# Moving one quad in four of the dense-gate right-hand rows from the Vector engine to GpSimd, with new semaphore counts and a new spread of the remaining quads through the ranking code

A Trainium2 kernel in raw Bass, reviewed for correctness before it was run.

## The reference

~~~python
import math
import jax, jax.numpy as jnp
from jax import lax
import numpy as np
D_MODEL = 1024
BATCH = 1
SEQ = 128
DEPTH = 1
DEC_BATCH = 1
DEC_SEQ = 512
PAST_LEN = 128
GRID_W = 64
N_DIFF_HEADS = 4
DIFF_HEAD_DIM = 64
ATT_WIDTH = N_DIFF_HEADS * 2 * DIFF_HEAD_DIM
N_FOURIER_GROUPS = 4
FOURIER_GROUP_DIM = 128
FOURIER_WIDTH = N_FOURIER_GROUPS * FOURIER_GROUP_DIM
MIX_WIDTH = ATT_WIDTH + FOURIER_WIDTH
IN_WIDTH = 3 * ATT_WIDTH + FOURIER_WIDTH
ROPE_BASE = 10000.0
Q_BLOCK = 128
N_PEER_HEADS = 8
PEER_KEY_DIM = 256
N_KEYS = 128
N_EXPERTS = N_KEYS * N_KEYS
PEER_TOPK = 16
TOKEN_BLOCK = 128
EPS = 1e-6
kernel_name = "hybrid_diffattn_fnet_peer_dit_step"
def rmsnorm(x, g):
    x32 = x.astype(jnp.float32)
    y = x32 * lax.rsqrt(jnp.mean(x32 * x32, axis=-1, keepdims=True) + EPS)
    return y.astype(x.dtype) * g
def modulation(cond, w_mod, b_mod):
    m = jax.nn.silu(cond) @ w_mod + b_mod
    return jnp.split(m[..., None, :], 6, axis=-1)
def axial_rope(n_tok):
    rows = n_tok // GRID_W
    row = jnp.repeat(jnp.arange(rows), GRID_W).astype(jnp.float32)
    col = jnp.tile(jnp.arange(GRID_W), rows).astype(jnp.float32)
    nf = DIFF_HEAD_DIM // 4
    inv = ROPE_BASE ** (-jnp.arange(nf, dtype=jnp.float32) / nf)
    ar = row[:, None] * inv
    ac = col[:, None] * inv
    ang = jnp.concatenate([ar, ar, ac, ac], axis=-1)
    return jnp.cos(ang)[:, None, None, :], jnp.sin(ang)[:, None, None, :]
def apply_rope(x, cos, sin):
    a, b, c, d = jnp.split(x, 4, axis=-1)
    rot = jnp.concatenate([-b, a, -d, c], axis=-1)
    return (x.astype(jnp.float32) * cos + rot.astype(jnp.float32) * sin).astype(x.dtype)
def split_in(h, w_in):
    B, S, _ = h.shape
    z = h @ w_in
    q = z[..., :ATT_WIDTH].reshape(B, S, N_DIFF_HEADS, 2, DIFF_HEAD_DIM)
    k = z[..., ATT_WIDTH:2 * ATT_WIDTH].reshape(B, S, N_DIFF_HEADS, 2, DIFF_HEAD_DIM)
    v = z[..., 2 * ATT_WIDTH:3 * ATT_WIDTH].reshape(B, S, N_DIFF_HEADS, 2 * DIFF_HEAD_DIM)
    f = z[..., 3 * ATT_WIDTH:]
    return q, k, v, f
def diff_lambda(lq1, lk1, lq2, lk2, lam_init):
    return (jnp.exp(jnp.sum((lq1 * lk1).astype(jnp.float32)))
            - jnp.exp(jnp.sum((lq2 * lk2).astype(jnp.float32))) + lam_init)
def diff_attention(q, k, v, lam):
    B, Sq, H, _, d = q.shape
    nb = Sq // Q_BLOCK
    scale = d ** -0.5
    qb = q.reshape(B, nb, Q_BLOCK, H, 2, d).swapaxes(0, 1)
    def block(qblk):
        s = jnp.einsum('bqhmd,bkhmd->mbhqk', qblk, k).astype(jnp.float32) * scale
        p = jax.nn.softmax(s, axis=-1)
        w = p[0] - lam * p[1]
        return jnp.einsum('bhqk,bkhe->bqhe', w.astype(v.dtype), v)
    o = lax.map(block, qb)
    return o.swapaxes(0, 1).reshape(B, Sq, H, 2 * d)
def fourier_mix(f, w_f):
    B, S, _ = f.shape
    fg = f.reshape(B, S, N_FOURIER_GROUPS, FOURIER_GROUP_DIM).astype(jnp.float32)
    spec = jnp.fft.fft2(fg, axes=(1, 3), norm='ortho').real.astype(f.dtype)
    return jnp.einsum('bsgc,gce->bsge', spec, w_f).reshape(B, S, FOURIER_WIDTH)
def mixer_merge(att, four, subln_g, lam_init, w_out):
    B, S = att.shape[:2]
    a = rmsnorm(att, subln_g) * (1.0 - lam_init)
    m = jnp.concatenate([a.reshape(B, S, ATT_WIDTH), four], axis=-1)
    return m @ w_out
def peer(h, w_query, sub_keys, expert_u, expert_v):
    B, S, D = h.shape
    T = B * S
    hf = h.reshape(T, D)
    q = (hf @ w_query).reshape(T, N_PEER_HEADS, 2, PEER_KEY_DIM // 2)
    s = jnp.einsum('thpk,hpnk->thpn', q, sub_keys)
    s1, i1 = lax.top_k(s[:, :, 0], PEER_TOPK)
    s2, i2 = lax.top_k(s[:, :, 1], PEER_TOPK)
    cand = (s1[..., :, None] + s2[..., None, :]).reshape(T, N_PEER_HEADS, PEER_TOPK * PEER_TOPK)
    cand_idx = (i1[..., :, None] * N_KEYS + i2[..., None, :]).reshape(T, N_PEER_HEADS, PEER_TOPK * PEER_TOPK)
    top_s, pos = lax.top_k(cand, PEER_TOPK)
    idx = jnp.take_along_axis(cand_idx, pos, axis=-1)
    g = jax.nn.softmax(top_s.astype(jnp.float32), axis=-1).astype(h.dtype)
    nb = T // TOKEN_BLOCK
    nk = N_PEER_HEADS * PEER_TOPK
    hb = hf.reshape(nb, TOKEN_BLOCK, D)
    ib = idx.reshape(nb, TOKEN_BLOCK, nk)
    gb = g.reshape(nb, TOKEN_BLOCK, nk)
    def block(args):
        hx, ix, gx = args
        a = jax.nn.gelu(jnp.einsum('tkd,td->tk', expert_u[ix], hx), approximate=False)
        return jnp.einsum('tk,tkd->td', gx * a, expert_v[ix])
    out = lax.map(block, (hb, ib, gb))
    return out.reshape(B, S, D)
def setup_inputs(seed: int = 0) -> dict:
    key = jax.random.key(seed)
    ks = jax.random.split(key, 24)
    f32 = jnp.float32
    nrm = lambda k, shp, sc: jax.random.normal(k, shp, f32) * sc
    D = D_MODEL
    cshape = (DEC_BATCH, DEPTH, PAST_LEN, N_DIFF_HEADS, 2 * DIFF_HEAD_DIM)
    return {
        "x_prompt": nrm(ks[0], (BATCH, SEQ, D), 1.0),
        "x_sample": nrm(ks[1], (DEC_BATCH, DEC_SEQ, D), 1.0),
        "cache_k": nrm(ks[2], cshape, 1.0),
        "cache_v": nrm(ks[3], cshape, 1.0),
        "c": nrm(ks[4], (DEC_BATCH, D), 1.0),
        "c_ctx": nrm(ks[5], (D,), 1.0),
        "w_mod": nrm(ks[6], (DEPTH, D, 6 * D), D ** -0.5),
        "b_mod": nrm(ks[7], (DEPTH, 6 * D), 0.01),
        "norm1_g": 1.0 + nrm(ks[8], (DEPTH, D), 0.05),
        "w_in": nrm(ks[9], (DEPTH, D, IN_WIDTH), D ** -0.5),
        "lam_q1": nrm(ks[10], (DEPTH, DIFF_HEAD_DIM), 0.1),
        "lam_k1": nrm(ks[11], (DEPTH, DIFF_HEAD_DIM), 0.1),
        "lam_q2": nrm(ks[12], (DEPTH, DIFF_HEAD_DIM), 0.1),
        "lam_k2": nrm(ks[13], (DEPTH, DIFF_HEAD_DIM), 0.1),
        "subln_g": 1.0 + nrm(ks[14], (DEPTH, 2 * DIFF_HEAD_DIM), 0.05),
        "w_fourier": nrm(ks[15], (DEPTH, N_FOURIER_GROUPS, FOURIER_GROUP_DIM, FOURIER_GROUP_DIM), FOURIER_GROUP_DIM ** -0.5),
        "w_out": nrm(ks[16], (DEPTH, MIX_WIDTH, D), MIX_WIDTH ** -0.5),
        "norm2_g": 1.0 + nrm(ks[17], (DEPTH, D), 0.05),
        "w_query": nrm(ks[18], (DEPTH, D, N_PEER_HEADS * PEER_KEY_DIM), D ** -0.5),
        "sub_keys": nrm(ks[19], (DEPTH, N_PEER_HEADS, 2, N_KEYS, PEER_KEY_DIM // 2), (PEER_KEY_DIM // 2) ** -0.5),
        "expert_u": nrm(ks[20], (DEPTH, N_EXPERTS, D), D ** -0.5),
        "expert_v": nrm(ks[21], (DEPTH, N_EXPERTS, D), 0.5),
        "final_g": 1.0 + nrm(ks[22], (D,), 0.05),
    }
def reference(x_prompt, x_sample, cache_k, cache_v, c, c_ctx, w_mod, b_mod, norm1_g, w_in,
              lam_q1, lam_k1, lam_q2, lam_k2, subln_g, w_fourier, w_out, norm2_g,
              w_query, sub_keys, expert_u, expert_v, final_g):
    B, S, _ = x_prompt.shape
    Bd, Sd, _ = x_sample.shape
    P = cache_k.shape[2]
    cos, sin = axial_rope(Sd)
    xp, xs = x_prompt, x_sample
    new_k, new_v = [], []
    for l in range(DEPTH):
        lam_init = 0.8 - 0.6 * math.exp(-0.3 * l)
        lam = diff_lambda(lam_q1[l], lam_k1[l], lam_q2[l], lam_k2[l], lam_init)
        sh1, sc1, g1, sh2, sc2, g2 = modulation(c_ctx, w_mod[l], b_mod[l])
        h = rmsnorm(xp, norm1_g[l]) * (1 + sc1) + sh1
        q, k, v, f = split_in(h, w_in[l])
        att = diff_attention(q, k, v, lam)
        four = fourier_mix(f, w_fourier[l])
        xp = xp + g1 * mixer_merge(att, four, subln_g[l], lam_init, w_out[l])
        h2 = rmsnorm(xp, norm2_g[l]) * (1 + sc2) + sh2
        xp = xp + g2 * peer(h2, w_query[l], sub_keys[l], expert_u[l], expert_v[l])
        new_k.append(k.reshape(B, S, N_DIFF_HEADS, 2 * DIFF_HEAD_DIM))
        new_v.append(v)
        sh1, sc1, g1, sh2, sc2, g2 = modulation(c, w_mod[l], b_mod[l])
        h = rmsnorm(xs, norm1_g[l]) * (1 + sc1) + sh1
        q, k, v, f = split_in(h, w_in[l])
        q = apply_rope(q, cos, sin)
        k = apply_rope(k, cos, sin)
        ck = cache_k[:, l].reshape(Bd, P, N_DIFF_HEADS, 2, DIFF_HEAD_DIM)
        k_all = jnp.concatenate([ck, k], axis=1)
        v_all = jnp.concatenate([cache_v[:, l], v], axis=1)
        att = diff_attention(q, k_all, v_all, lam)
        four = fourier_mix(f, w_fourier[l])
        xs = xs + g1 * mixer_merge(att, four, subln_g[l], lam_init, w_out[l])
        h2 = rmsnorm(xs, norm2_g[l]) * (1 + sc2) + sh2
        xs = xs + g2 * peer(h2, w_query[l], sub_keys[l], expert_u[l], expert_v[l])
    y_prompt = rmsnorm(xp, final_g)
    y_sample = rmsnorm(xs, final_g)
    state_k = jnp.stack(new_k, axis=1)
    state_v = jnp.stack(new_v, axis=1)
    return (y_prompt, y_sample, state_k, state_v)
_drawn_inputs = setup_inputs
def setup_inputs(seed=0):
    import zlib
    import numpy as np
    out = dict(_drawn_inputs(seed))
    spreads = {}
    factors = {'lam_q1': 5.712}
    for name, (base, spread) in spreads.items():
        noise = np.random.default_rng([zlib.crc32(name.encode()), seed]).standard_normal(out[name].shape)
        drawn = base * np.exp(spread * noise) if base else spread * noise
        out[name] = __import__('jax').numpy.asarray(drawn.astype(out[name].dtype))
    for name, factor in factors.items():
        out[name] = (out[name] * factor).astype(out[name].dtype)
    return out
~~~

## The kernel before

This version passed the check below.

Parts that the change does not touch are left out, as marked.

~~~python
import math
from contextlib import ExitStack
import numpy as np
import concourse.bass as bass
from concourse import mybir
ds = bass.ds
P = 128
D = 1024
KD = D // P
NBLK = 5
NSMP = 4
H = 4
DH = 64
NC = 512
HC = NC // 2
MOD_CH = 12
MOD_FIRST = 6
IN_CH = 4
OUT_CH = 2
KEYS_S = 640
PH = 8
TOPK = 16
NCAND = 80
NKEY = 128
SLOTS = PH * TOPK
LAM_INIT = 0.8 - 0.6 * math.exp(-0.3 * 0)
EPS = 1e-6
NEG = -3.0e38
WRING = 3
NB1 = NKEY
NDEN = 3
TD = NDEN * P
PAIRS = NB1 // 2
SPARSE = (4, 0)
RPB = 4
RR = 8
SEG = NB1 // 4
ORDER = (1, 2, 3, 4, 0)
FIN = (4, 0, 1, 2, 3)
QUAD = 4
QUADS = P // QUAD
HALFQ = QUADS // 2
LR, RR1 = 4, 4
def mods_ahead(ci):
    return [MOD_FIRST + 2 * (ci - 1) + w for w in range(2)]
def chunk_order():
    order = [("mod", j) for j in range(MOD_FIRST)]
    for ci in range(IN_CH):
        order += [("mod", j) for j in mods_ahead(ci)] if ci else []
        order.append(("in", ci))
    return {name: i for i, name in enumerate(order)}
def _phase1_jobs():
    jobs = [(("mod", j), "act") for j in range(MOD_FIRST)]
    jobs.append((("keyT", "cache"), "act"))
    jobs += [(("hT", b, half), "dve") for b in range(NBLK) for half in range(2)]
    for ci, (c, turned) in enumerate((("k", None), ("q", "k"), ("v", "q"), ("f", None))):
        if ci:
            jobs += [(("mod", j), "act") for j in mods_ahead(ci)]
        for b in range(NBLK):
            jobs.append((("z", c, b), "dve" if c in ("k", "q") and b else "act"))
            if b and c in ("k", "q"):
                jobs.append((("headT", c, b - 1), "act"))
            if b == 0 and turned:
                jobs.append((("headT", turned, NBLK - 1), "act"))
    jobs += [(("fold", 0), "act"), (("fold", 1), "dve")]
    units = [(s, g) for s in range(2) for g in range(4)]
    for i, u in enumerate(units):
        jobs += [(("fcos",) + u, "act"), (("fsin",) + u, "dve")]
# ... lines 69 to 96 left out
def program(nc, xall, condT, w_mod, b_mod, norm1_g, w_in, lam4, subln_g, w_fourier, w_out, norm2_g,
# ... lines 98 to 100 left out
    ALU, ACT, AX = mybir.AluOpType, mybir.ActivationFunctionType, mybir.AxisListType
    B1, B2 = Banks(_phase1_jobs(), 8), Banks(_phase2_jobs(), 4)
    ctx = ExitStack()
    with ctx:
        def sb(name, shape, dt=f32):
            return ctx.enter_context(nc.sbuf_tensor(name, shape, dt))
        def sem(name):
            return ctx.enter_context(nc.semaphore(name))
# ... lines 109 to 117 left out
        ss4 = sb("ss4", [P, 2, H])
        iota = sb("iota", [P, NKEY])
        places = sb("places", [P, TOPK], bf16)
        idx = sb("idx", [P, 2, SLOTS], u32)
# ... lines 122 to 125 left out
        gsum = sb("gsum", [P, 2, PH])
        rhs_more = sb("rhs_more", [P, QUAD, NKEY])
        XO, G2O, MO, BO, WO, CO = 0, 5120, 7168, 13312, 18432, 35840
        ARENA = 51200
        with ExitStack() as over:
            def laid(name, shape, dt):
                return over.enter_context(nc.sbuf_tensor(name, shape, dt))
# ... lines 133 to 138 left out
        with nc.sbuf_tensor("arena_w", [P, ARENA - WO], f32) as arena_w:
# ... lines 140 to 142 left out
        X = cutout(XO, 5120).rearrange("p (b d) -> p b d", b=NBLK)
# ... lines 144 to 152 left out
        M = cutout(MO, 6144).rearrange("p (c w d) -> p c w d", c=2, w=3)
# ... lines 154 to 159 left out
        gbuf = cutout(WO, NKEY * P).rearrange("p (i t) -> p i t", i=NKEY)
        lhs1 = [cutout(lo + w * 512, 512).rearrange("p (t n) -> p t n", t=QUAD)
                for lo in (WO + 16384, MO + 5120) for w in range(2)]
        rhs1 = [cutout(CO + 14336 + w * 512, 512).rearrange("p (t n) -> p t n", t=QUAD) for w in range(2)] + [rhs_more[:, :, :],
                cutout(XO + 1280, 512).rearrange("p (t n) -> p t n", t=QUAD)]
        onehot = cutout(XO, 1024).bitcast(bf16).rearrange("p (s j) -> p s j", j=TOPK)
        cand = cutout(XO + 2048, 2 * NCAND).rearrange("p (h n) -> p h n", h=2)
# ... lines 167 to 175 left out
        identb, onesb, downb = [cutout(XO + 1024 + 64 * i, 64).bitcast(bf16) for i in range(3)]
        selT = cutout(XO + 3584, 512).rearrange("p (r w t) -> p r w t", r=2, w=2)
        sel1 = cutout(XO + 4096, 128).bitcast(bf16).rearrange("p (r n) -> p r n", r=2)
        best = cutout(XO + 4352, 256).rearrange("p (h w j) -> p h w j", h=PH, w=2)
# ... lines 180 to 185 left out
        XF = cutout(MO, 5120).rearrange("p (b d) -> p b d", b=NBLK)
# ... lines 187 to 211 left out
        V = creg[:, 5632:8704].rearrange("p (b n) -> p b n", b=6)
# ... lines 213 to 217 left out
        F = creg[:, 9984:12544].rearrange("p (b n) -> p b n", b=NBLK)
# ... lines 219 to 223 left out
        x1_d = nc.dram_tensor("x1_scratch", (NBLK * P, D), f32, kind="Internal").ap()
        gates_d = nc.dram_tensor("gates_scratch", (NB1, P, TD), f32, kind="Internal").ap()
        h2_d = nc.dram_tensor("h2_scratch", (P, D), f32, kind="Internal").ap()
        ps = ctx.enter_context(nc.psum_tensor("ps", [P, 8, NC], f32))
        s_x = sem("s_x"); s_cond = sem("s_cond"); s_const = sem("s_const"); s_bmod = sem("s_bmod")
        s_gbc = sem("s_gbc"); s_kc = sem("s_kc"); s_vc = sem("s_vc"); s_rope = sem("s_rope")
        s_dft = sem("s_dft"); s_wq = sem("s_wq"); s_keys = sem("s_keys"); s_fing = sem("s_fing")
        s_chunk = [sem(f"s_chunk{i}") for i in range(WRING)]
        s_chunk_used = sem("s_chunk_used")
        s_xr = [sem(f"s_xr{b}") for b in range(NBLK)]
        s_out = sem("s_out")
        s_set = sem("s_set"); s_exps = sem("s_exps"); s_sil = sem("s_sil")
        s_lamsum = sem("s_lamsum"); s_lamexp = sem("s_lamexp"); s_lam = sem("s_lam")
        s_fill1 = sem("s_fill1"); s_hthi = sem("s_hthi"); s_whi = sem("s_whi"); s_wlo = sem("s_wlo"); s_wused = sem("s_wused"); s_act1 = sem("s_act1"); s_dve1 = sem("s_dve1")
        s_rows = sem("s_rows"); s_bc = sem("s_bc")
        s_sq1 = sem("s_sq1"); s_var1 = sem("s_var1"); s_rstd1 = sem("s_rstd1"); s_h1 = sem("s_h1"); s_mod2 = sem("s_mod2")
        s_scores = sem("s_scores"); s_amax = sem("s_amax"); s_exp = sem("s_exp"); s_w = sem("s_w")
        s_wT = sem("s_wT"); s_wTc = sem("s_wTc"); s_pv = sem("s_pv"); s_praw = sem("s_praw"); s_asq = sem("s_asq"); s_avar = sem("s_avar")
        s_arstd = sem("s_arstd"); s_att = sem("s_att"); s_attT = sem("s_attT"); s_mix = sem("s_mix")
        s_fill2 = sem("s_fill2"); s_act2 = sem("s_act2"); s_dve2 = sem("s_dve2")
        s_x1 = sem("s_x1"); s_sq2 = sem("s_sq2"); s_var2 = sem("s_var2"); s_rstd2 = sem("s_rstd2"); s_h2 = sem("s_h2")
        s_top = sem("s_top"); s_gexp = sem("s_gexp"); s_idx = sem("s_idx"); s_gate = sem("s_gate")
        s_staged = sem("s_staged"); s_ix = sem("s_ix")
        s_spill = sem("s_spill"); s_xf = sem("s_xf"); s_wq7 = sem("s_wq7")
        s_selT = sem("s_selT"); s_selfill = sem("s_selfill"); s_diff = sem("s_diff"); s_dsq = sem("s_dsq"); s_lhs1 = sem("s_lhs1"); s_rhs1 = sem("s_rhs1")
        s_gq = sem("s_gq"); s_gev = sem("s_gev"); s_gout = [sem(f"s_gout{i}") for i in range(2)]
        s_hThi = sem("s_hThi"); s_hTlo = sem("s_hTlo"); s_acc0 = sem("s_acc0")
        s_uin = [sem(f"s_uin{i}") for i in range(2)]
        s_vin = [sem(f"s_vin{i}") for i in range(2)]
        s_gin = [sem(f"s_gin{i}") for i in range(2)]
        s_uhi = sem("s_uhi"); s_ulo = sem("s_ulo"); s_vhi = sem("s_vhi"); s_vlo = sem("s_vlo")
        s_a = sem("s_a"); s_ge = sem("s_ge"); s_c = sem("s_c"); s_chi = sem("s_chi"); s_clo = sem("s_clo")
        s_v = sem("s_v"); s_h2out = sem("s_h2out"); s_h2in = sem("s_h2in")
        s_row = [sem(f"s_row{i}") for i in range(RR)]
        s_used = sem("s_used"); s_gelu = sem("s_gelu"); s_coef = sem("s_coef")
        s_x2 = sem("s_x2"); s_sq3 = sem("s_sq3"); s_var3 = sem("s_var3"); s_rstd3 = sem("s_rstd3"); s_y = sem("s_y")
        s_step = sem("s_step"); s_setp = sem("s_setp")
        CHUNK = chunk_order()
        DFT_C = MOD_CH + IN_CH
        OUT_C = DFT_C + 1
        CHUNKS = OUT_C + OUT_CH
        IN_ORDER = {"k": 0, "q": 1, "v": 2, "f": 3}
        IN_COL = {"q": 0, "k": 1, "v": 2, "f": 3}
        w_mod_v = w_mod.rearrange("(k p) n -> p k n", p=P)
        w_in_v = w_in.rearrange("(k p) n -> p k n", p=P)
        w_out_v = w_out.rearrange("(k p) n -> p k n", p=P)
        dftS = chunk[:, DFT_C % WRING].rearrange("p (m s) n -> p m s n", m=2)
        w_query_v = w_query.rearrange("(k p) n -> p k n", p=P)
        UNITS = [(b, h) for b in range(NBLK) for h in range(H)]
        block = ctx.enter_context(nc.Block())
        @block.sync
        def _(sp):
            for i in range(CHUNKS):
# ... lines 277 to 280 left out
                if i < DFT_C:
                    kind, at = list(CHUNK)[i]
                    c = at if kind == "mod" else [IN_COL[x] for x in ("k", "q", "v", "f")][at]
                    src = (w_mod_v if kind == "mod" else w_in_v)[:, :, c * NC:(c + 1) * NC]
                elif i == DFT_C:
# ... lines 286 to 315 left out
            sp.dma_start(h2_d, H2[4]).then_inc(s_h2out, 16)
            for b in range(1, NDEN + 1):
                for half in range(2):
                    sp.wait_ge(s_gev, QUADS * (b - 1) + QUADS // 2 * (half + 1))
                    t0 = half * (P // 2)
                    sp.dma_start(gates_d[:, :, (b - 1) * P + t0:(b - 1) * P + t0 + P // 2].rearrange("i p t -> p i t"),
# ... lines 322 to 325 left out
            for half in range(2):
                sp.wait_ge(s_gout[half], 16 * NDEN)
            for j in range(2):
                load_v(j, j)
                load_gates(j, j)
            sp.wait_ge(s_hTlo, 1)
            sp.wait_ge(s_gev, QUADS * NDEN)
            for n in range(2, 4):
                sp.wait_ge(s_ulo, n - 1)
# ... lines 335 to 362 left out
        def _(pool):
            pool.iota(iota[:, :], pattern=[[1, NKEY]], base=0, channel_multiplier=0,
                      allow_small_or_imprecise_dtypes=True).then_inc(s_setp, 1)
            pool.memset(powe[:, :], -0.5).then_inc(s_setp, 1)
            pool.wait_ge(s_setp, 2)
            def spread_mod(j):
                pool.wait_ge(s_rows, j + 1)
                part, half = j // 2, j % 2
                for q in range(4):
# ... lines 372 to 375 left out
                    else:
                        dst = G2[:, c, cols] if part == 5 else M[:, c, {2: G1, 3: SH2, 4: SC2}[part], cols]
                    pool.partition_broadcast(dst, rows[32 * q:32 * q + 1, j % 2, :], P).then_inc(s_bc, 1)
            for j in range(4):
                spread_mod(j)
            pool.wait_ge(s_bc, 16)
            pool.wait_ge(s_var1, 1)
            pool.tensor_tensor(rstd[:, :], ss[:, :], powe[:, 0:NBLK], ALU.pow).then_inc(s_rstd1, 1)
            pool.wait_ge(s_rstd1, 1)
            for j in range(4, MOD_CH):
                spread_mod(j)
            pool.wait_ge(s_bc, 4 * MOD_CH)
            for b in range(NBLK):
                pool.wait_ge(s_avar, b + 1)
                pool.tensor_tensor(ss4[:, 1, :], ss4[:, 0, :], powe[:, 0:H], ALU.pow).then_inc(s_arstd, 1)
            for b in range(NBLK):
                pool.wait_ge(s_var2, b + 1)
                pool.tensor_tensor(rstd[:, b:b + 1], ss[:, b:b + 1], powe[:, 0:1], ALU.pow).then_inc(s_rstd2, 1)
            def stage_rows(k, i, g, count):
                at = (2 * i + g) * RR
                src = idx[:, k, at:at + RR] if isinstance(i, int) else idx[:, k, ds(at, RR)]
                pool.tensor_copy(idxn[:, g, :], src).then_inc(s_ix, 1)
                pool.wait_ge(s_ix, 2 * i + g + count + 1)
                pool.sem_inc(s_staged, 1)
            def fetch(table, i, g, count, row, first):
                if not first and row % 2 == 0:
                    pool.wait_ge(s_used, ((2 * i + g + count) * RR + row) - RR + 2)
                    pool.sem_inc(s_staged, 1)
                pool.indirect_dma_start(
                    out=rowr[row], out_offset=None, in_=table,
                    in_offset=bass.IndirectOffsetOnAxis(ap=idxn[:, g, row:row + 1], axis=0)
                ).then_inc(s_row[row], 16)
            def sixteen(table, k, i, count, first=False):
                for g in range(2):
                    stage_rows(k, i, g, count)
                    for row in range(RR):
                        fetch(table, i, g, count, row, first and g == 0)
            pool.wait_ge(s_idx, 1)
            pool.wait_ge(s_fill2, B2.total)
            for half in range(2):
                pool.wait_ge(s_gout[half], 16 * NDEN)
            sixteen(expert_u, 0, 0, 0, True)
            with pool.Fori(1, SLOTS // 16) as i:
                sixteen(expert_u, 0, i, 0)
            pool.wait_ge(s_idx, 2)
            for n, (table, k) in enumerate(((expert_u, 1), (expert_v, 0), (expert_v, 1))):
                with pool.Fori(0, SLOTS // 16) as i:
                    sixteen(table, k, i, (n + 1) * SLOTS // RR)
            for n, b in enumerate(FIN):
                pool.wait_ge(s_var3, n + 1)
                pool.tensor_tensor(rstd[:, b:b + 1], ss[:, b:b + 1], powe[:, 0:1], ALU.pow).then_inc(s_rstd3, 1)
        @block.scalar
        def _(act):
            act.dma_start(cond[:, :, :], condT).then_inc(s_cond, 16)
            act.dma_start(bmod, b_mod).then_inc(s_bmod, 16)
            act.dma_start(ident[:, :], ident_d).then_inc(s_const, 16)
            act.dma_start(lamv[:, :, :], lam4.unsqueeze(0).broadcast_to([P, 4, DH])).then_inc(s_const, 16)
            act.dma_start(gsub[:, :], subln_g.unsqueeze(1)).then_inc(s_const, 16)
            act.dma_start(gbc[:, 0, :], norm1_g.unsqueeze(0).broadcast_to([P, D])).then_inc(s_gbc, 16)
            act.dma_start(gbc[:, 1, :], norm2_g.unsqueeze(0).broadcast_to([P, D])).then_inc(s_gbc, 16)
            act.dma_start(ktc, cache_k).then_inc(s_kc, 16)
            act.wait_ge(s_cond, 16)
# ... lines 438 to 486 left out
            for ci, c in enumerate(("k", "q")):
                if ci:
                    between(1)
                for b in range(NBLK):
# ... lines 491 to 498 left out
                    else:
                        dst = kT if c == "k" else qT
                        at = (b - 1) * P if c == "q" or b == 1 else b * P
                        heads_out(("headT", c, b - 1), dst[:, :, at:at + P])
                    if b == 0 and ci:
                        heads_out(("headT", "k", NBLK - 1), kT[:, :, 5 * P:6 * P])
# ... lines 505 to 557 left out
            def att_squares(b):
# ... lines 559 to 563 left out
                for h in range(H):
                    ins = act.activation(squares[:, h * P:(h + 1) * P], att[:, h * P:(h + 1) * P], ACT.Square,
                                         accum_out=ss4[:, 0, h:h + 1])
                ins.then_inc(s_asq, 1)
            def att_out(b):
                act.wait_ge(s_attT, b + 1)
# ... lines 570 to 595 left out
            def one_hot(q):
                act.wait_ge(s_diff, q + 1)
                if q >= LR:
                    act.wait_ge(s_gq, q - LR + 1)
                act.activation(lhs1[q % LR], ps[:, 6 + q % 2, :].rearrange("p (t n) -> p t n", t=QUAD),
                               ACT.Square).then_inc(s_dsq, 1)
                act.wait_ge(s_dsq, q + 1)
                act.activation(lhs1[q % LR], lhs1[q % LR], ACT.Relu, bias=1.0, scale=-1.0).then_inc(s_lhs1, 1)
            def dense_gates(b, p):
                q = (b - 1) * QUADS + p
                act.wait_ge(s_gq, q + 1)
                act.copy(gbuf[:, :, p * QUAD:(p + 1) * QUAD],
                         ps[:, 4 + q % 2, :].rearrange("p (t n) -> p n t", t=QUAD)).then_inc(s_gev, 1)
                if p + LR - 1 < QUADS:
                    one_hot(q + LR - 1)
            def query_out(b, g):
                act.copy(qTq, bank2("query", b, g).rearrange("p (g t) -> p g t", g=4)).then_inc(s_act2, 1)
            def sel_out(b):
                act.wait_ge(s_selfill, b)
                act.copy(selT[:, b % 2], ps[:, 6, 0:2 * P].rearrange("p (w t) -> p w t", w=2)).then_inc(s_selT, 1)
                for p in range(LR - 1):
                    one_hot((b - 1) * QUADS + p)
# ... lines 618 to 628 left out
            for n, b in enumerate(ORDER):
# ... lines 630 to 633 left out
                for p in range(QUADS):
# ... lines 635 to 644 left out
                    if bd >= 2 and p in (0, HALFQ):
                        act.wait_ge(s_gout[p // HALFQ], 16 * (bd - 1))
                    if bd == 1 and p == 0:
                        act.wait_ge(s_h2out, 16)
# ... lines 649 to 682 left out
        def _(dve):
            steps = [0]
            def link(ins):
                steps[0] += 1
                ins.then_inc(s_step, 1)
                dve.wait_ge(s_step, steps[0])
            dve.wait_ge(s_setp, 1)
# ... lines 690 to 720 left out
            def rope(c, b, count):
# ... lines 722 to 736 left out
                for w in range(2):
                    sw = sin[:, :, w, :].unsqueeze(1).broadcast_to([P, 8, 2, 16])
                    ins = dve.tensor_tensor(t1[:, :, :, w, :], zu[:, :, :, 1 - w, :], sw, ALU.mult)
                steps[0] += 1
                ins.then_inc(s_step, 1)
                dve.wait_ge(s_step, steps[0])
                dve.tensor_tensor(out, ropet[:, 0, :], ropet[:, 1, :], ALU.add).then_inc(s_dve1, 1)
# ... lines 744 to 749 left out
            for b in range(NBLK):
                for half in range(2):
                    dve.wait_ge(s_hthi, 2 * b + half + 1)
                    at = (slice(None), slice(4 * half, 4 * half + 4), slice(b * P, (b + 1) * P))
                    dve.tensor_tensor(HT_lo[at], ps[:, B1.pos[("hT", b, half)] % 8, :].rearrange("p (k t) -> p k t", k=4),
                                      HT_hi[at].bitcast(f32), ALU.subtract).then_inc(s_dve1, 1)
            weights_low(0)
            dve.wait_ge(s_rope, 32)
# ... lines 758 to 826 left out
                link(dve.scalar_tensor_tensor(out=H2[b], in0=X[:, b], scalar=rstd[:, b:b + 1],
                                              in1=M[:, c, SC2, :], op0=ALU.mult, op1=ALU.mult))
                dve.tensor_tensor(H2[b], H2[b], M[:, c, SH2, :], ALU.add).then_inc(s_h2, 1)
            dve.wait_ge(s_bc, 4 * MOD_CH)
            for b in range(NBLK):
                c = min(b, 1)
                dve.wait_ge(s_xr[b], 16)
                for half in range(2):
                    cols = slice(half * NC, (half + 1) * NC)
                    src = bank2("merge", b, half)
                    dve.tensor_tensor(H2[b][:, cols], src, M[:, c, G1, cols], ALU.mult).then_inc(s_dve2, 1)
                    dve.wait_ge(s_dve2, B2.emptied(B2.pos[("merge", b, half)])[1])
                    dve.tensor_tensor(X[:, b, cols], X[:, b, cols], H2[b][:, cols], ALU.add).then_inc(s_x1, 1)
                if b:
                    make_h2(b - 1)
            make_h2(NBLK - 1)
            def note(ins):
                steps[0] += 1
                ins.then_inc(s_step, 1)
                return steps[0]
            quads = [0]
            def gate_quads(b, count):
                for _ in range(count if b else 0):
                    gate_rows(b, quads[0] % QUADS)
                    quads[0] += 1
            def key_tops(b, g, bd=0, share=(0, 0, 0)):
                bank = bank2("score", b, g).rearrange("p (h w n) -> p h w n", h=2, w=2)
                chains = [(hh, w) for hh in range(2) for w in range(2)]
                done = [note(dve.max(best[:, 2 * g + hh, w, 0:8], bank[:, hh, w, :])) for hh, w in chains]
                gate_quads(bd, share[0])
                for c, (hh, w) in enumerate(chains):
                    h = 2 * g + hh
                    dve.wait_ge(s_step, done[c])
                    dve.max_index(besti[:, h, w, 0:8], best[:, h, w, 0:8], bank[:, hh, w, :])
                    ins = dve.match_replace(rest[hh][:, w, :], best[:, h, w, 0:8], bank[:, hh, w, :], NEG)
                    done[c] = note(ins)
                gate_quads(bd, share[1])
                for c, (hh, w) in enumerate(chains):
                    dve.wait_ge(s_step, done[c])
                    done[c] = note(dve.max(best[:, 2 * g + hh, w, 8:16], rest[hh][:, w, :]))
                gate_quads(bd, share[2])
                for c, (hh, w) in enumerate(chains):
                    h = 2 * g + hh
                    dve.wait_ge(s_step, done[c])
                    ins = dve.max_index(besti[:, h, w, 8:16], best[:, h, w, 8:16], rest[hh][:, w, :])
                    if c == 3:
                        ins.then_inc(s_dve2, 1)
            def pair_tops(g, bd=0, share=(0, 0, 0)):
                hs = slice(2 * g, 2 * g + 2)
                dve.tensor_tensor(cand[:, :, 0:16], best[:, hs, 0, 0:1].broadcast_to([P, 2, 16]),
# ... lines 877 to 882 left out
                done = [sums, sums]
                gate_quads(bd, share[0])
                for hh in range(2):
                    dve.wait_ge(s_step, done[hh])
                    done[hh] = note(dve.max(top[:, 2 * g + hh, 0:8], cand[:, hh, :]))
                gate_quads(bd, share[1])
                for hh in range(2):
                    h = 2 * g + hh
                    dve.wait_ge(s_step, done[hh])
                    dve.max_index(pos[:, h, 0:8], top[:, h, 0:8], cand[:, hh, :])
                    done[hh] = note(dve.match_replace(cand2[hh], top[:, h, 0:8], cand[:, hh, :], NEG))
                gate_quads(bd, share[2])
                for hh in range(2):
                    dve.wait_ge(s_step, done[hh])
                    done[hh] = note(dve.max(top[:, 2 * g + hh, 8:16], cand2[hh]))
                for hh in range(2):
                    h = 2 * g + hh
                    dve.wait_ge(s_step, done[hh])
                    done[hh] = note(dve.max_index(pos[:, h, 8:16], top[:, h, 8:16], cand2[hh]))
            def select(n, bd=0, share=(0, 0, 0, 0)):
                b = ORDER[n]
                link(dve.tensor_copy(gsum[:, 1, :], top[:, :, 0]))
# ... lines 905 to 910 left out
                link(dve.scalar_tensor_tensor(out=far, in0=flat(posb), scalar=9.0, in1=flat(pos),
                                              op0=ALU.is_equal, op1=ALU.mult))
                dve.tensor_scalar(rowf, flat(posb), -1.0, 0.0, ALU.add, ALU.max)
                dve.tensor_scalar(colf, flat(posb), 1.0, 8.0, ALU.is_equal, ALU.mult)
                link(dve.tensor_tensor(lowf, flat(pos), far, ALU.subtract))
                dve.tensor_tensor(ranks[:, 0, :], rowf, far, ALU.add)
                link(dve.tensor_tensor(ranks[:, 1, :], colf, lowf, ALU.add))
                if bd:
                    dve.wait_ge(s_selfill, bd)
                for w in range(2):
                    gate_quads(bd, share[2 * w])
                    link(dve.tensor_tensor(onehot, ranks[:, w, :].unsqueeze(2).broadcast_to([P, SLOTS, TOPK]),
                                           places[:, :].unsqueeze(1).broadcast_to([P, SLOTS, TOPK]), ALU.is_equal))
                    o4 = onehot.rearrange("p (h s) j -> p h s j", h=PH)
                    eqs = note(dve.tensor_tensor(o4, o4, idxf[:, :, w, :].unsqueeze(2).broadcast_to([P, PH, TOPK, TOPK]), ALU.mult))
                    gate_quads(bd, share[2 * w + 1])
                    dve.wait_ge(s_step, eqs)
                    for n_ in (8, 4, 2):
# ... lines 929 to 934 left out
            def gate_weights(n):
# ... lines 936 to 939 left out
                dve.tensor_tensor(gates[:, min(b, 1), :].rearrange("p (h j) -> p h j", h=PH), top[:, :, :],
                                  gsum[:, 0, :].unsqueeze(2).broadcast_to([P, PH, TOPK]), ALU.mult).then_inc(s_gate, 1)
            def gate_rows(b, p):
                if p == 0:
                    dve.wait_ge(s_selT, b)
                q = (b - 1) * QUADS + p
                if q >= RR1:
                    dve.wait_ge(s_gq, q - RR1 + 1)
                for t in range(QUAD):
                    at = p * QUAD + t
                    ins = dve.tensor_scalar(rhs1[q % RR1][:, t, :], iota[:, :], selT[:, b % 2, 0, at:at + 1],
                                            selT[:, b % 2, 1, at:at + 1], ALU.is_equal, ALU.mult)
                ins.then_inc(s_rhs1, 1)
            def ranking(n, b, bd, keys_share, pairs_share, select_share):
                for g in range(4):
                    key_tops(b, g, bd, keys_share if g else (0,) + keys_share[1:])
                    dve.wait_ge(s_step, steps[0])
                    pair_tops(g, bd, pairs_share)
                if n + 1 == NBLK:
                    dve.wait_ge(s_hThi, 1)
                    dve.tensor_tensor(hT_lo[:, :, :], h2T[:, :, P:P + TD], hT_hi[:, :, :].bitcast(f32),
                                      ALU.subtract).then_inc(s_hTlo, 1)
                    split_u(0, 0)
                    split_u(1, 1)
                dve.wait_ge(s_step, steps[0])
                select(n, bd, select_share)
            def split_u(n, r):
                dve.wait_ge(s_uhi, n + 1)
                dve.tensor_tensor(U_lo[:, r], U_in[:, r], U_hi[:, r].bitcast(f32), ALU.subtract).then_inc(s_ulo, 1)
            def split_v(n, r):
                dve.wait_ge(s_vhi, n + 1)
                dve.tensor_tensor(V_lo[:, r], V_in[:, r], V_hi[:, r].bitcast(f32), ALU.subtract).then_inc(s_vlo, 1)
            dve.wait_ge(s_out, 32)
            dve.wait_ge(s_spill, 16 * NBLK)
            dve.tensor_copy(identb, ident[:, :])
            dve.tensor_scalar(downb, iota[:, :], -1.0, None, ALU.mult)
            link(dve.memset(onesb, 0.0))
            dve.memset(onesb[0:1, :], 1.0)
            for n, b in enumerate(ORDER):
                bd = n if 1 <= n <= NDEN else 0
                ranking(n, b, bd, (1, 2, 1), (0, 1, 1), (2, 2, 2, 3))
                gate_weights(n)
            def experts(i, last, row):
                for j in range(2):
                    n = i * 2 + j
                    dve.wait_ge(s_gin[j], 16 * (i + 1))
                    dve.wait_ge(s_ge, n + 1)
                    dve.tensor_tensor(act_t[:, j], act_t[:, j], gate_in[:, j], ALU.mult).then_inc(s_c, 1)
                    row(i, 4 * j)
                    if not last:
                        split_u(n + 2, j)
                    row(i, 4 * j + 1)
                    dve.wait_ge(s_chi, n + 1)
                    dve.tensor_tensor(C_lo[:, j], act_t[:, j], C_hi[:, j].bitcast(f32), ALU.subtract).then_inc(s_clo, 1)
                    if not (last and j):
                        split_v(n + 1, 1 - j)
                    row(i, 4 * j + 2)
                    row(i, 4 * j + 3)
            def dot_row(k):
                def go(i, q):
                    if isinstance(i, int) and q == 0:
                        dve.wait_ge(s_h2in, 16)
                    dve.wait_ge(s_row[q], 16 * (i + 1))
                    at = (i - 16 * k) * 8 + q
                    dst = dots[:, k, at:at + 1] if isinstance(at, int) else dots[:, k, ds(at, 1)]
                    dve.scalar_tensor_tensor(out=rowr[q], in0=rowr[q], scalar=1.0, in1=h2row[k],
                                             op0=ALU.mult, op1=ALU.mult, accum_out=dst).then_inc(s_used, 1)
                return go
            def add_row(k):
                def go(i, q):
                    dve.wait_ge(s_row[q], 16 * (i + 1))
                    dve.wait_ge(s_used, i * 8 + q)
                    at = (i - 32 - 16 * k) * 8 + q
                    c = dots[:, k, at:at + 1] if isinstance(at, int) else dots[:, k, ds(at, 1)]
                    dve.scalar_tensor_tensor(out=accS[:, k], in0=rowr[q], scalar=c, in1=accS[:, k],
                                             op0=ALU.mult, op1=ALU.add).then_inc(s_used, 1)
# ... lines 1016 to 1045 left out
            dve.wait_ge(s_gate, NBLK)
            dve.wait_ge(s_gq, QUADS * NDEN)
            dve.memset(cutout(XO, 2 * D), 0.0).then_inc(s_acc0, 1)
            dve.wait_ge(s_acc0, 1)
# ... lines 1050 to 1069 left out
        def _(pe):
# ... lines 1071 to 1081 left out
            def modulation(j):
# ... lines 1083 to 1093 left out
                for q in range(4):
                    at = q // 2 * HC
                    bias = bmod[:, j * NC + at:j * NC + at + HC] if j < 8 else bmod_late[:, j % 2 * NC + at:j % 2 * NC + at + HC]
                    last = nc.tensor.matmul(out[32 * q:32 * q + 32, 0:HC], ones[:, :], bias, start=False, stop=True)
# ... lines 1098 to 1285 left out
            def selT_fill(b):
                pe.wait_ge(s_gate, b)
                out = ps[:, 6, :]
                if b > 1:
                    pe.wait_ge(s_dsq, QUADS * (b - 1))
                for w, src in enumerate((sel[:, 0, :], gates[:, 1, :])):
                    last = nc.tensor.transpose(out[:, w * P:(w + 1) * P], src, ident[:, :])
                last.then_inc(s_selfill, 1)
                pe.wait_ge(s_selT, b)
                for p in range(LR - 1):
                    differences(b, p)
            def differences(b, p):
                q = (b - 1) * QUADS + p
                if q >= 2:
                    pe.wait_ge(s_dsq, q - 1)
                out = ps[:, 6 + q % 2, :]
                nc.tensor.matmul(out, sel1[:, (b - 1) % 2, :],
                                 identb[:, p * QUAD:(p + 1) * QUAD].unsqueeze(2).broadcast_to([P, QUAD, NKEY]),
                                 start=True, stop=False)
                nc.tensor.matmul(out, onesb[:, :], downb[:, :].unsqueeze(1).broadcast_to([P, QUAD, NKEY]),
                                 start=False, stop=True).then_inc(s_diff, 1)
            def dense_gates(b, p):
                q = (b - 1) * QUADS + p
                pe.wait_ge(s_lhs1, q + 1)
                pe.wait_ge(s_rhs1, q + 1)
                if q >= 2:
                    pe.wait_ge(s_gev, q - 1)
                for t in range(QUAD):
                    last = nc.tensor.matmul(ps[:, 4 + q % 2, t * P:(t + 1) * P], lhs1[q % LR][:, t, :],
                                            rhs1[q % RR1][:, t, :], start=True, stop=True)
                last.then_inc(s_gq, 1)
                if p + LR - 1 < QUADS:
                    differences(b, p + LR - 1)
            pe.wait_ge(s_wq, 16)
            pe.wait_ge(s_wq7, 16)
            pe.wait_ge(s_keys, 16)
            pe.wait_ge(s_act2, B2.emptied(B2.pos[("h2T", NBLK - 1, 1)])[1])
            whole_query(ORDER[0], 0)
            whole_query(ORDER[0], 1)
            for n, b in enumerate(ORDER):
                bd = n if 1 <= n <= NDEN else 0
                if bd:
                    selT_fill(bd)
                ahead = [(b, 2), (b, 3)]
                if n + 1 < NBLK:
                    ahead += [(ORDER[n + 1], 0), (ORDER[n + 1], 1)]
                for p in range(QUADS + 1):
                    if p % 8 == 0 and 0 < p <= 8 * len(ahead):
                        score(*ahead[p // 8 - 1])
                    if p % 2 == 0 and p < 8 * len(ahead):
                        query(*ahead[p // 8], p // 2 % 4)
                    if bd and p < QUADS:
                        dense_gates(bd, p)
            def products3(out, hi, lo, rhi, rlo, start, stop):
                nc.tensor.matmul(out, hi, rhi, start=start, stop=False)
# ... lines 1341 to 1350 left out
            def sums_v(n, j, start, stop):
                pe.wait_ge(s_clo, n + 1)
                pe.wait_ge(s_vlo, n + 1)
                for b in range(NDEN):
                    tok = slice(b * P, (b + 1) * P)
                    for half in range(2):
# ... lines 1357 to 1369 left out
            scores_u(0, 0, True)
            pe.wait_ge(s_gev, QUADS * NDEN)
            experts(0, True, False)
            with pe.Fori(1, PAIRS - 1) as i:
# ... lines 1374 to 1394 left out
def kernel(**inputs):
# ... lines 1396 to 1415 left out
    args = [nc.dram_tensor(f"in_{k}", v.shape, f32, kind="ExternalInput").ap() for k, v in arrays.items()]
    outs = {"y": (NBLK * P, D), "state_k": (P, NC), "state_v": (P, NC)}
    args += [nc.dram_tensor(f"out_{k}", s, f32, kind="ExternalOutput").ap() for k, s in outs.items()]
# ... lines 1419 to 1424 left out
~~~

## The change

The dense-gate phase builds, for each quad of tokens, a right-hand tile `rhs1` that the Tensor engine multiplies with one-hot rows. The change hands every fourth quad (ring slot `AIDED`) to GpSimd, which would otherwise be idle there. GpSimd signals on its own semaphore `s_rhs1p`, and the Tensor engine chooses which semaphore to await by quad number. The Vector engine then places 24 quads per block, instead of 32, between the steps of its top-k ranking, so the ranking chain becomes shorter.

~~~diff
--- before.py
+++ after.py
@@ -40,8 +40,9 @@
 QUAD = 4
 QUADS = P // QUAD
 HALFQ = QUADS // 2
 LR, RR1 = 4, 4
+AIDED = RR1 - 1
 def mods_ahead(ci):
     return [MOD_FIRST + 2 * (ci - 1) + w for w in range(2)]
 def chunk_order():
     order = [("mod", j) for j in range(MOD_FIRST)]
@@ -244,9 +245,9 @@
         s_x1 = sem("s_x1"); s_sq2 = sem("s_sq2"); s_var2 = sem("s_var2"); s_rstd2 = sem("s_rstd2"); s_h2 = sem("s_h2")
         s_top = sem("s_top"); s_gexp = sem("s_gexp"); s_idx = sem("s_idx"); s_gate = sem("s_gate")
         s_staged = sem("s_staged"); s_ix = sem("s_ix")
         s_spill = sem("s_spill"); s_xf = sem("s_xf"); s_wq7 = sem("s_wq7")
-        s_selT = sem("s_selT"); s_selfill = sem("s_selfill"); s_diff = sem("s_diff"); s_dsq = sem("s_dsq"); s_lhs1 = sem("s_lhs1"); s_rhs1 = sem("s_rhs1")
+        s_selT = sem("s_selT"); s_selfill = sem("s_selfill"); s_diff = sem("s_diff"); s_dsq = sem("s_dsq"); s_lhs1 = sem("s_lhs1"); s_rhs1 = sem("s_rhs1"); s_rhs1p = sem("s_rhs1p")
         s_gq = sem("s_gq"); s_gev = sem("s_gev"); s_gout = [sem(f"s_gout{i}") for i in range(2)]
         s_hThi = sem("s_hThi"); s_hTlo = sem("s_hTlo"); s_acc0 = sem("s_acc0")
         s_uin = [sem(f"s_uin{i}") for i in range(2)]
         s_vin = [sem(f"s_vin{i}") for i in range(2)]
@@ -409,8 +410,22 @@
                 for g in range(2):
                     stage_rows(k, i, g, count)
                     for row in range(RR):
                         fetch(table, i, g, count, row, first and g == 0)
+            def gate_rows(b, p):
+                q = (b - 1) * QUADS + p
+                if p == AIDED:
+                    pool.wait_ge(s_selT, b)
+                if q >= RR1:
+                    pool.wait_ge(s_gq, q - RR1 + 1)
+                for t in range(QUAD):
+                    at = p * QUAD + t
+                    ins = pool.tensor_scalar(rhs1[AIDED][:, t, :], iota[:, :], selT[:, b % 2, 0, at:at + 1],
+                                             selT[:, b % 2, 1, at:at + 1], ALU.is_equal, ALU.mult)
+                ins.then_inc(s_rhs1p, 1)
+            for b in range(1, NDEN + 1):
+                for p in range(AIDED, QUADS, RR1):
+                    gate_rows(b, p)
             pool.wait_ge(s_idx, 1)
             pool.wait_ge(s_fill2, B2.total)
             for half in range(2):
                 pool.wait_ge(s_gout[half], 16 * NDEN)
@@ -847,9 +862,9 @@
             quads = [0]
             def gate_quads(b, count):
                 for _ in range(count if b else 0):
                     gate_rows(b, quads[0] % QUADS)
-                    quads[0] += 1
+                    quads[0] += 2 if quads[0] % RR1 == AIDED - 1 else 1
             def key_tops(b, g, bd=0, share=(0, 0, 0)):
                 bank = bank2("score", b, g).rearrange("p (h w n) -> p h w n", h=2, w=2)
                 chains = [(hh, w) for hh in range(2) for w in range(2)]
                 done = [note(dve.max(best[:, 2 * g + hh, w, 0:8], bank[:, hh, w, :])) for hh, w in chains]
@@ -976,9 +991,9 @@
             link(dve.memset(onesb, 0.0))
             dve.memset(onesb[0:1, :], 1.0)
             for n, b in enumerate(ORDER):
                 bd = n if 1 <= n <= NDEN else 0
-                ranking(n, b, bd, (1, 2, 1), (0, 1, 1), (2, 2, 2, 3))
+                ranking(n, b, bd, (1, 1, 1), (0, 1, 0), (2, 2, 2, 3))
                 gate_weights(n)
             def experts(i, last, row):
                 for j in range(2):
                     n = i * 2 + j
@@ -1306,9 +1321,12 @@
                                  start=False, stop=True).then_inc(s_diff, 1)
             def dense_gates(b, p):
                 q = (b - 1) * QUADS + p
                 pe.wait_ge(s_lhs1, q + 1)
-                pe.wait_ge(s_rhs1, q + 1)
+                if q % RR1 == AIDED:
+                    pe.wait_ge(s_rhs1p, q // RR1 + 1)
+                else:
+                    pe.wait_ge(s_rhs1, q // RR1 * AIDED + q % RR1 + 1)
                 if q >= 2:
                     pe.wait_ge(s_gev, q - 1)
                 for t in range(QUAD):
                     last = nc.tensor.matmul(ps[:, 4 + q % 2, t * P:(t + 1) * P], lhs1[q % LR][:, t, :],
~~~

## The check

The check is the build for the chip, then a run in the instruction-level simulator with its race detector on. The run must end, and the outputs must be finite and agree with the reference within bounds. The ways it can end:

A. it passes
B. a data race: two accesses to the same memory (SBUF, PSUM or DRAM) that nothing orders, a PSUM bank conflict among them
C. a semaphore race: a wait that different increments can meet, or an increment or clear that is not ordered with a wait and can change what the wait sees
D. deadlock or hang: instructions wait on each other for ever, whether the build finds the cycle, the simulator stops, or the run times out
E. NaN or inf turns up in an output or on the way
F. wrong values: finite, but they differ from the reference by more than the check allows
G. a read of memory that was never written or still holds another tile's data, or an access out of bounds
H. the build refuses the kernel: no space, an operand or instruction that the hardware rules do not allow, or a check of the builder such as low-precision accumulation
I. the chip stops the program with an error

## The review, before the run

**Ring slot and write-after-read.** GpSimd writes only `rhs1[AIDED]`, at XO+1280 to 1791. That is clear of `identb`/`onesb`/`downb` (XO+1024 to 1215) and of `cand` (XO+2048). Before refilling it waits `s_gq >= q - RR1 + 1`, which is the end of quad q-4, the previous reader of that slot. Safe.

**Old contents of that slot.** It lies in `X`. GpSimd's first write follows `pool.wait_ge(s_selT, b)`. That chains through `s_selfill` and `s_gate` to the Vector engine, which had waited `s_spill`. Safe.

**selT and iota.** `selT[:, b % 2]` is rewritten two blocks later, after `selT_fill(b + 2)`. The Tensor engine reaches that only after consuming every `s_rhs1p` of block b. GpSimd wrote `iota` itself and waited `s_setp` 2. Safe.

**Semaphore counts.** GpSimd makes 8 increments per block. Quad 3 needs 1, quad 7 needs 2 and quad 35 needs 9, which `q // RR1 + 1` gives. The Vector engine visits quads 0, 1, 2, 4, 5, 6, and so on. `q // RR1 * AIDED + q % RR1 + 1` gives 1, 2, 3, 4 for quads 0, 1, 2, 4. Correct.

**Calls per block.** `key_tops` makes 2+3+3+3 = 11 calls, `pair_tops` 4 and `select` 9, for a total of 24. `quads[0]` then stands at a multiple of 32, so `p == 0` recurs at each block. Correct.

**Engine and operands.** `tensor_scalar` on GpSimd has SBUF operands only, so the ban on PSUM is respected. `is_equal` with pointer scalars on that engine is a small build risk.

**Progress between the Vector and Tensor engines: the least trusted place.** The total of 24 is right, but the calls must also come early enough. The Tensor engine runs in order, and `score(*ahead[p // 8 - 1])` puts score (b,2) at p=8 and score (b,3) at p=16. Each comes after `dense_gates` of all lower p. `key_tops(b, g)` opens with `bank2("score", b, g)` and four `dve.max` reads of that bank, and only then reaches its first `gate_quads`. The body of `bank2` is not shown, but no other fill wait is visible at its users, so it must hold the wait on `s_fill2`.

- Before `key_tops(b, 2)`, score (b,2) needs quads 0 to 7, six of them from the Vector engine. Calls made: 2+1+3+1 = 7. Enough.
- Before `key_tops(b, 3)`, score (b,3) needs quads 0 to 15. Twelve are from the Vector engine: 0, 1, 2, 4, 5, 6, 8, 9, 10, 12, 13, 14. Calls made: 2+1+3+1+3+1 = 11, ending at quad 13.

Quad 14 is the twelfth call. It sits at `gate_quads(bd, share[0])` inside `key_tops(b, 3)`, behind the reads of score (b,3).

The Tensor engine at p=14 of block 1 waits for `s_rhs1 >= 14 // 4 * 3 + 2 + 1 = 12` and sees 11. It therefore never reaches p=16. The Vector engine waits for the fill of score (b,3), which comes only at p=16. This is a cycle.

GpSimd cannot break it, because it supplies only quads 3, 7, 11 and 15. The Scalar engine's later work depends on `s_gq`, which also stops.

The old shares gave 3+2+4+2+4+2 = 17 calls before `key_tops(b, 3)` against 16 needed. That margin of one has become a deficit of one. The cycle arises at the first dense block (`bd == 1`), before any output of this phase.

**Numerics.** The same comparison and multiply in fp32 are used, so the values would be unchanged if the run finished.

Chances: A 3%, B 1%, C 1%, D 92%, E 0%, F 1%, G 0%, H 2%, I 0%.

Forecast: D

## The result

The version deadlocked.

~~~text
DeadlockException: Deadlock detected!
simulate(): machine quiescent with 30 timeline(s) still parked — deadlock:
  core 0 I-115: parked on SemWait { wait: SyncWait { sync_type: semaphore, id: 181, ant_name: Some("s_gev"), wait_mode: sem_ge_imm, wait_value: Some(16), wait_reg: None }, receive_overhead_ns: 0 }
  core 0 I-1639: parked on SemWait { wait: SyncWait { sync_type: semaphore, id: 180, ant_name: Some("s_gq"), wait_mode: sem_ge_imm, wait_value: Some(15), wait_reg: None }, receive_overhead_ns: 8 }
  core 0 I-1641: parked on DeviceAcquire { device: Engine { engine: Activation, component: WAIT_STAGE }, role: OTHER, parts: DeviceParts { mask: 65535, mode: 0 } }
  core 0 I-335: parked on SemWait { wait: SyncWait { sync_type: semaphore, id: 180, ant_name: Some("s_gq"), wait_mode: sem_ge_imm, wait_value: Some(16), wait_reg: None }, receive_overhead_ns: 35 }
  core 0 I-336: parked on DeviceAcquire { device: Engine { engine: Pool, component: WAIT_STAGE }, role: OTHER, parts: DeviceParts { mask: 65535, mode: 0 } }
  core 0 I-337: parked on DeviceAcquire { device: Engine { engine: Pool, component: WAIT_STAGE }, role: OTHER, parts: DeviceParts { mask: 65535, mode: 0 } }
  core 0 I-338: parked on DeviceAcquire { device: Engine { engine: Pool, component: WAIT_STAGE }, role: OTHER, parts: DeviceParts { mask: 65535, mode: 0 } }
  core 0 I-340: parked on DeviceAcquire { device: Engine { engine: Pool, component: WAIT_STAGE }, role: OTHER, parts: DeviceParts { mask: 65535, mode: 0 } }
  core 0 I-341: parked on DeviceAcquire { device: Engine { engine: Pool, component: WAIT_STAGE }, role: OTHER, parts: DeviceParts { mask: 65535, mode: 0 } }
  core 0 I-342: parked on DeviceAcquire { device: Engine { engine: Pool, component: WAIT_STAGE }, role: OTHER, parts: DeviceParts { mask: 65535, mode: 0 } }
  core 0 I-343: parked on DeviceAcquire { device: Engine { engine: Pool, component: WAIT_STAGE }, role: OTHER, parts: DeviceParts { mask: 65535, mode: 0 } }
  core 0 I-345: parked on DeviceAcquire { device: Engine { engine: Pool, component: WAIT_STAGE }, role: OTHER, parts: DeviceParts { mask: 65535, mode: 0 } }
  core 0 I-350: parked on DeviceAcquire { device: Engine { engine: Pool, component: ISSUE_QUEUE }, role: OTHER, parts: DeviceParts { mask: 65535, mode: 0 } }
  core 0 I-3512: parked on SemWait { wait: SyncWait { sync_type: semaphore, id: 156, ant_name: Some("s_fill2"), wait_mode: sem_ge_imm, wait_value: Some(36), wait_reg: None }, receive_overhead_ns: 7 }
  core 0 I-3513: parked on DeviceAcquire { devi
~~~

## The repair

A later version passed the same check. Against the failing version:

~~~diff
--- before.py
+++ after.py
@@ -986,19 +986,19 @@
                 dve.tensor_tensor(V_lo[:, r], V_in[:, r], V_hi[:, r].bitcast(f32), ALU.subtract).then_inc(s_vlo, 1)
             dve.wait_ge(s_out, 32)
             dve.wait_ge(s_spill, 16 * NBLK)
             dve.tensor_copy(identb, ident[:, :])
             dve.tensor_scalar(downb, iota[:, :], -1.0, None, ALU.mult)
             link(dve.memset(onesb, 0.0))
             dve.memset(onesb[0:1, :], 1.0)
             for n, b in enumerate(ORDER):
                 bd = n if 1 <= n <= NDEN else 0
-                ranking(n, b, bd, (1, 1, 1), (0, 1, 0), (2, 2, 2, 3))
+                ranking(n, b, bd, (1, 2, 1), (0, 1, 0), (1, 1, 1, 2))
                 gate_weights(n)
             def experts(i, last, row):
                 for j in range(2):
                     n = i * 2 + j
                     dve.wait_ge(s_gin[j], 16 * (i + 1))
                     dve.wait_ge(s_ge, n + 1)
                     dve.tensor_tensor(act_t[:, j], act_t[:, j], gate_in[:, j], ALU.mult).then_inc(s_c, 1)
                     row(i, 4 * j)
                     if not last:
~~~

## Why

The change leaves the Vector engine's 24 `rhs1` quads per block too thinly spread before `key_tops(b, 3)`. The cause is the new shares line, `ranking(n, b, bd, (1, 1, 1), (0, 1, 0), (2, 2, 2, 3))`.

**Code order on the Tensor engine.** In `for p in range(QUADS + 1):`, the call `score(*ahead[p // 8 - 1])` issues score (b,3) at p=16. That comes after `dense_gates(bd, p)` for p = 0 to 15. Those 16 quads need twelve from the Vector engine (0, 1, 2, 4, 5, 6, 8, 9, 10, 12, 13, 14) and four from GpSimd (3, 7, 11, 15).

**Code order on the Vector engine.** `key_tops(b, 3)` first takes `bank2("score", b, g)` and reads that bank with `dve.max`. Only afterwards does it reach `gate_quads(bd, share[0])`. Calls made before it are:

- `key_tops` 0, 1, 2: 2 + 3 + 3 = 8
- `pair_tops` 0, 1, 2: 1 + 1 + 1 = 3
- total: 11, the last being quad 13

Quad 14 is the twelfth call, and it sits behind the read of score (b,3). In block 1, `dense_gates` at p=14 waits for `s_rhs1` to reach `14 // 4 * 3 + 2 + 1` = 12, and the count stands at 11. The Tensor engine thus waits for quad 14 from the Vector engine. The Vector engine waits for score (b,3), which the Tensor engine issues only at p=16.

**The tool's message fits.**

- `s_gq` 15, with Activation instructions queued behind, is `act.wait_ge(s_gq, q + 1)` for q=14. Quads 0 to 13 are therefore finished and quad 14 is not.
- `s_gq` 16, with Pool instructions queued behind, is `q - RR1 + 1` for q=19. GpSimd has issued quads 3, 7, 11 and 15 and cannot help.
- `s_gev` 16 is the Sync engine's wait for the first half of block 1.
- `s_fill2` 36 fits the Vector engine's wait for the score bank.

**The repair.** It edits one line, and its three tuples do different work.

- `(1, 2, 1)` is the cure. The calls before `key_tops(b, 3)` become 3+1+4+1+4+1 = 14 against 12 needed. Before `key_tops(b, 2)` they are 9 against 6.
- `(1, 1, 1, 2)` does not break the cycle. It keeps the total at 24: 15 from `key_tops`, 4 from `pair_tops` and 5 from `select`. Without it the total would be 28, and `quads[0]` would run past the block while `b` stayed the same.
- `(0, 1, 0)` is unchanged from the failing version.

This cures the fault rather than silencing the check, because quad 14 now precedes the wait for score (b,3). GpSimd's `gate_rows`, `s_rhs1p` and the Tensor engine's new wait values stay as they were, and the later version passed with them.

**Not settled.** The message is cut off before the Tensor engine's wait on `s_rhs1` appears. It names no engine for I-3512. The order of the phase-two jobs is not printed, so the value 36 cannot be counted out to score (b,3).

## On a chip

A chip would hang in the same way, since the Tensor engine's matmuls and the Vector engine's instructions go in program order and each of the two engines waits for an increment that stands behind the other's wait. This rests on the code; the Trainium skill's page "Debugging Trainium Hangs" lists an unsatisfiable set of semaphore waits as a cause of kernel hangs. No chip run is shown.

## The review in hindsight

The forecast and the cause were right. The deciding step was to go past the per-block total, which is correct at 24, and count how many calls come before each score bank is read: "Calls made: 2+1+3+1+3+1 = 11, ending at quad 13". Setting that against the Tensor engine's wait value of 12 at p=14 gave the exact place of the stop, and the parked `s_gq` wait of 15 agrees with it.

One link was inferred, and the review said so: that `bank2` holds the wait on `s_fill2`. The parked `s_fill2` wait supports it, though the message names no engine for that instruction. The count for the old shares, 17 against 16, showed that the earlier version had a margin of one call, and it explains why small-looking tuple edits mattered.

## What to carry to other kernels

When one engine interleaves feeding another with reading that engine's results, matching totals do not prove progress. For each result it waits on, count how many items it has already supplied and compare that with how many the other engine needs before producing the result. Redo this count whenever work moves to a third engine or the interleaving shares change, since the helper shifts which item is next as well as how many remain. When shares are moved earlier to restore progress, check that the total per block still comes out exactly.
